# Token-major output path for the sample chunks of the HGRN mixer, with spread queries and an earlier prompt head normalisation

A Trainium2 kernel in raw Bass, reviewed for correctness before it was run.

## The reference

~~~python
import jax, jax.numpy as jnp
from jax import lax
import numpy as np
D_MODEL = 1024
BATCH = 1
SEQ = 512
DEPTH = 2
DEC_BATCH = 8
DEC_SEQ = 4
PAST_LEN = 1024
PAGE_SIZE = 128
HEAD_DIM = 64
N_HEADS_A = 8
N_KV_A = 2
KV_REP = N_HEADS_A // N_KV_A
WINDOW = 128
ROT_DIM = HEAD_DIM // 4
ROPE_THETA = 500000.0
ATTN_SCALE = HEAD_DIM ** -0.5
NEG_INF = -1e30
N_HEADS_B = 4
DK_B = 128
DV_B = 128
HGRN_CHUNK = 64
N_B_LAYERS = (DEPTH + 1) // 2
CONV_W = 31
N_KEYS = 128
N_EXPERTS = N_KEYS * N_KEYS
PEER_HEADS = 8
PEER_TOPK = 16
PEER_DKH = 128
PEER_BLOCK = 256
NORM_EPS = 1e-6
QA = N_HEADS_A * HEAD_DIM
KVA = N_KV_A * HEAD_DIM
QB = N_HEADS_B * DK_B
VB = N_HEADS_B * DV_B
IN0_SPLITS = (QA, QA + KVA, QA + 2 * KVA, QA + 2 * KVA + QB, QA + 2 * KVA + 2 * QB, QA + 2 * KVA + 2 * QB + VB)
IN0_WIDTH = QA + 2 * KVA + 2 * QB + 2 * VB
MIX0_WIDTH = QA + VB
kernel_name = 'hybrid_swa_hgrn2_conformer_peer_step'
def rms_norm(x, g):
    xf = x.astype(jnp.float32)
    y = xf * lax.rsqrt(jnp.mean(xf * xf, axis=-1, keepdims=True) + NORM_EPS)
    return (y * g.astype(jnp.float32)).astype(x.dtype)
def rope_partial(x, pos):
    inv = ROPE_THETA ** (-jnp.arange(0, ROT_DIM, 2, dtype=jnp.float32) / ROT_DIM)
    ang = pos[:, None] * inv[None, :]
    c = jnp.cos(ang)[:, None, :]
    s = jnp.sin(ang)[:, None, :]
    xf = x.astype(jnp.float32)
    half = ROT_DIM // 2
    x1 = xf[..., :half]
    x2 = xf[..., half:ROT_DIM]
    out = jnp.concatenate([x1 * c - x2 * s, x2 * c + x1 * s, xf[..., ROT_DIM:]], axis=-1)
    return out.astype(x.dtype)
def sink_softmax(s, mask, sinks):
    s = jnp.where(mask, s, NEG_INF)
    sk = jnp.broadcast_to(sinks.astype(jnp.float32).reshape(N_KV_A, KV_REP, 1, 1), s.shape[:-1] + (1,))
    p = jax.nn.softmax(jnp.concatenate([s, sk], axis=-1), axis=-1)
    return p[..., :-1]
def swa_prompt(q, k, v, sinks):
    B, T = q.shape[0], q.shape[1]
    nb = T // WINDOW
    qb = q.reshape(B, nb, WINDOW, N_KV_A, KV_REP, HEAD_DIM)
    def with_prev(xb):
        prev = jnp.concatenate([jnp.zeros_like(xb[:, :1]), xb[:, :-1]], axis=1)
        return jnp.concatenate([prev, xb], axis=2)
    kk = with_prev(k.reshape(B, nb, WINDOW, N_KV_A, HEAD_DIM))
    vv = with_prev(v.reshape(B, nb, WINDOW, N_KV_A, HEAD_DIM))
    s = jnp.einsum('bnqgrd,bnkgd->bngrqk', qb, kk, preferred_element_type=jnp.float32) * ATTN_SCALE
    qi = jnp.arange(WINDOW)[:, None]
    ki = jnp.arange(2 * WINDOW)[None, :]
    dist = qi + WINDOW - ki
    blk = jnp.arange(nb)[:, None, None]
    mask = (dist >= 0) & (dist < WINDOW) & ((blk > 0) | (ki >= WINDOW))
    p = sink_softmax(s, mask[None, :, None, None], sinks)
    o = jnp.einsum('bngrqk,bnkgd->bnqgrd', p.astype(v.dtype), vv)
    return o.reshape(B, T, QA)
def swa_decode(q, k, v, k_past, v_past, sinks):
    B, T = q.shape[0], q.shape[1]
    wb = k_past.shape[1]
    kk = jnp.concatenate([k_past.astype(k.dtype), k], axis=1)
    vv = jnp.concatenate([v_past.astype(v.dtype), v], axis=1)
    qg = q.reshape(B, T, N_KV_A, KV_REP, HEAD_DIM)
    s = jnp.einsum('btgrd,bkgd->bgrtk', qg, kk, preferred_element_type=jnp.float32) * ATTN_SCALE
    dist = (wb + jnp.arange(T))[:, None] - jnp.arange(wb + T)[None, :]
    mask = (dist >= 0) & (dist < WINDOW)
    p = sink_softmax(s, mask, sinks)
    o = jnp.einsum('bgrtk,bkgd->btgrd', p.astype(v.dtype), vv).reshape(B, T, QA)
    return o, kk[:, -wb:], vv[:, -wb:]
def hgrn_scan(q, k, i, logf, s0):
    B, H, T = q.shape[0], q.shape[1], q.shape[2]
    C = min(HGRN_CHUNK, T)
    n = -(-T // C)
    pad = n * C - T
    def prep(x):
        x = jnp.pad(x, ((0, 0), (0, 0), (0, pad), (0, 0)))
        return jnp.moveaxis(x.reshape(B, H, n, C, x.shape[-1]), 2, 0)
    tril = jnp.tril(jnp.ones((C, C), dtype=bool))[:, :, None]
    def step(S, xs):
        qc, kc, ic, lc = xs
        b = jnp.cumsum(lc, axis=2)
        o = jnp.einsum('bhtk,bhkv->bhtv', qc * jnp.exp(b), S)
        diff = b[:, :, :, None, :] - b[:, :, None, :, :]
        decay = jnp.where(tril, jnp.exp(jnp.where(tril, diff, 0.0)), 0.0)
        a = jnp.einsum('bhtk,bhtsk,bhsk->bhts', qc, decay, kc)
        o = o + jnp.einsum('bhts,bhsv->bhtv', a, ic)
        bl = b[:, :, -1:, :]
        S = jnp.exp(bl[:, :, 0, :, None]) * S + jnp.einsum('bhsk,bhsv->bhkv', kc * jnp.exp(bl - b), ic)
        return S, o
    S, o = lax.scan(step, s0, (prep(q), prep(k), prep(i), prep(logf)))
    o = jnp.moveaxis(o, 0, 2).reshape(B, H, n * C, i.shape[-1])[:, :, :T]
    return o, S
def even_mixer(h, pos, k_past, v_past, s_past, b_idx, w_in0, attn_q_norm_g, attn_k_norm_g, attn_sinks,
               hgrn_lb, hgrn_o_norm_g, w_out0):
    B, T = h.shape[0], h.shape[1]
    z = h @ w_in0
    qa, ka, va, qb, fb, ib, gb = jnp.split(z, IN0_SPLITS, axis=-1)
    q = rope_partial(rms_norm(qa.reshape(B, T, N_HEADS_A, HEAD_DIM), attn_q_norm_g), pos)
    k = rope_partial(rms_norm(ka.reshape(B, T, N_KV_A, HEAD_DIM), attn_k_norm_g), pos)
    v = va.reshape(B, T, N_KV_A, HEAD_DIM)
    if k_past is None:
        attn = swa_prompt(q, k, v, attn_sinks)
        k_win, v_win = k[:, -WINDOW:], v[:, -WINDOW:]
    else:
        attn, k_win, v_win = swa_decode(q, k, v, k_past, v_past, attn_sinks)
    lb = jnp.cumsum(jax.nn.softmax(hgrn_lb.astype(jnp.float32), axis=0), axis=0)[b_idx].reshape(N_HEADS_B, DK_B)
    fr = fb.astype(jnp.float32).reshape(B, T, N_HEADS_B, DK_B)
    logf = jnp.log(lb + (1.0 - lb) * jax.nn.sigmoid(fr))
    kb = (1.0 - lb) * jax.nn.sigmoid(-fr)
    qh = jax.nn.silu(qb.astype(jnp.float32)).reshape(B, T, N_HEADS_B, DK_B)
    ih = ib.astype(jnp.float32).reshape(B, T, N_HEADS_B, DV_B)
    s0 = jnp.zeros((B, N_HEADS_B, DK_B, DV_B), jnp.float32) if s_past is None else s_past.astype(jnp.float32)
    tr = lambda x: x.transpose(0, 2, 1, 3)
    o, s_new = hgrn_scan(tr(qh), tr(kb), tr(ih), tr(logf), s0)
    o = rms_norm(tr(o), hgrn_o_norm_g) * jax.nn.silu(gb.astype(jnp.float32).reshape(B, T, N_HEADS_B, DV_B))
    hg = o.reshape(B, T, VB).astype(h.dtype)
    out = jnp.concatenate([attn, hg], axis=-1) @ w_out0
    return out, k_win, v_win, s_new.astype(h.dtype)
def conv_mixer(h, buf, conv_w_pw1, conv_b_pw1, conv_w_dw, conv_b_dw, conv_ln_g, conv_ln_b, conv_w_pw2):
    B = h.shape[0]
    a = h @ conv_w_pw1 + conv_b_pw1
    u = a[..., :D_MODEL] * jax.nn.sigmoid(a[..., D_MODEL:])
    if buf is None:
        buf = jnp.zeros((B, CONV_W - 1, D_MODEL), u.dtype)
    up = jnp.concatenate([buf.astype(u.dtype), u], axis=1)
    c = lax.conv_general_dilated(up, conv_w_dw[:, None, :].astype(up.dtype), (1,), 'VALID',
                                 dimension_numbers=('NWC', 'WIO', 'NWC'),
                                 feature_group_count=D_MODEL) + conv_b_dw
    cf = c.astype(jnp.float32)
    mu = jnp.mean(cf, axis=-1, keepdims=True)
    var = jnp.mean(jnp.square(cf - mu), axis=-1, keepdims=True)
    ln = (cf - mu) * lax.rsqrt(var + NORM_EPS) * conv_ln_g.astype(jnp.float32) + conv_ln_b.astype(jnp.float32)
    y = jax.nn.silu(ln).astype(h.dtype) @ conv_w_pw2
    return y, up[:, -(CONV_W - 1):]
def peer(h, w_q, sub_keys, u_tab, v_tab):
    B, T, D = h.shape
    n = B * T
    blk = min(PEER_BLOCK, n)
    nb = -(-n // blk)
    xs = jnp.pad(h.reshape(n, D), ((0, nb * blk - n), (0, 0))).reshape(nb, blk, D)
    def block(xb):
        q = (xb @ w_q).reshape(blk, PEER_HEADS, 2, PEER_DKH)
        sc = jnp.einsum('nhpd,hpkd->nhpk', q, sub_keys, preferred_element_type=jnp.float32)
        sv, si = lax.top_k(sc, PEER_TOPK)
        cand = (sv[:, :, 0, :, None] + sv[:, :, 1, None, :]).reshape(blk, PEER_HEADS, PEER_TOPK * PEER_TOPK)
        cidx = (si[:, :, 0, :, None] * N_KEYS + si[:, :, 1, None, :]).reshape(blk, PEER_HEADS, PEER_TOPK * PEER_TOPK)
        fv, fi = lax.top_k(cand, PEER_TOPK)
        eidx = jnp.take_along_axis(cidx, fi, axis=-1)
        gate = jax.nn.softmax(fv, axis=-1)
        uu = jnp.take(u_tab, eidx, axis=0)
        act = jax.nn.gelu(jnp.einsum('nd,nhed->nhe', xb, uu).astype(jnp.float32), approximate=False)
        vv = jnp.take(v_tab, eidx, axis=0)
        return jnp.einsum('nhe,nhed->nd', (gate * act).astype(xb.dtype), vv)
    y = lax.map(block, xs).reshape(nb * blk, D)[:n]
    return y.reshape(B, T, D)
def trunk(x, pos, k_past, v_past, s_past, conv_past, norm_mix_g, norm_ffn_g, w_in0, attn_q_norm_g,
          attn_k_norm_g, attn_sinks, hgrn_lb, hgrn_o_norm_g, w_out0, conv_w_pw1, conv_b_pw1, conv_w_dw,
          conv_b_dw, conv_ln_g, conv_ln_b, conv_w_pw2, peer_w_q, peer_keys, peer_u, peer_v):
    for l in range(DEPTH):
        h = rms_norm(x, norm_mix_g[l])
        if l % 2 == 0:
            m, k_win, v_win, s_new = even_mixer(h, pos, k_past, v_past, s_past, l // 2, w_in0, attn_q_norm_g,
                                                attn_k_norm_g, attn_sinks, hgrn_lb, hgrn_o_norm_g, w_out0)
        else:
            m, conv_new = conv_mixer(h, conv_past, conv_w_pw1, conv_b_pw1, conv_w_dw, conv_b_dw,
                                     conv_ln_g, conv_ln_b, conv_w_pw2)
        x = x + m.astype(x.dtype)
        x = x + peer(rms_norm(x, norm_ffn_g[l]), peer_w_q[l], peer_keys[l], peer_u[l], peer_v[l]).astype(x.dtype)
    return x, k_win, v_win, s_new, conv_new
def setup_inputs(seed: int = 0) -> dict:
    key = jax.random.key(seed)
    ks = jax.random.split(key, 26)
    f32 = jnp.float32
    nrm = lambda k, shape, scale: jax.random.normal(k, shape, f32) * scale
    return {
        'x_prompt': nrm(ks[0], (BATCH, SEQ, D_MODEL), 1.0),
        'x_sample': nrm(ks[1], (DEC_BATCH, DEC_SEQ, D_MODEL), 1.0),
        'cache_swa_k': nrm(ks[2], (DEC_BATCH, WINDOW, N_KV_A, HEAD_DIM), 1.0),
        'cache_swa_v': nrm(ks[3], (DEC_BATCH, WINDOW, N_KV_A, HEAD_DIM), 1.0),
        'state_hgrn': nrm(ks[4], (DEC_BATCH, N_HEADS_B, DK_B, DV_B), 0.5),
        'state_conv': nrm(ks[5], (DEC_BATCH, CONV_W - 1, D_MODEL), 0.5),
        'norm_mix_g': 1.0 + nrm(ks[6], (DEPTH, D_MODEL), 0.05),
        'norm_ffn_g': 1.0 + nrm(ks[7], (DEPTH, D_MODEL), 0.05),
        'w_in0': nrm(ks[8], (D_MODEL, IN0_WIDTH), D_MODEL ** -0.5),
        'attn_q_norm_g': 1.0 + nrm(ks[9], (HEAD_DIM,), 0.05),
        'attn_k_norm_g': 1.0 + nrm(ks[10], (HEAD_DIM,), 0.05),
        'attn_sinks': nrm(ks[11], (N_HEADS_A,), 0.5),
        'hgrn_lb': nrm(ks[12], (N_B_LAYERS + 1, QB), 0.5),
        'hgrn_o_norm_g': 1.0 + nrm(ks[13], (DV_B,), 0.05),
        'w_out0': nrm(ks[14], (MIX0_WIDTH, D_MODEL), MIX0_WIDTH ** -0.5),
        'conv_w_pw1': nrm(ks[15], (D_MODEL, 2 * D_MODEL), D_MODEL ** -0.5),
        'conv_b_pw1': nrm(ks[16], (2 * D_MODEL,), 0.02),
        'conv_w_dw': nrm(ks[17], (CONV_W, D_MODEL), CONV_W ** -0.5),
        'conv_b_dw': nrm(ks[18], (D_MODEL,), 0.02),
        'conv_ln_g': 1.0 + nrm(ks[19], (D_MODEL,), 0.05),
        'conv_ln_b': nrm(ks[20], (D_MODEL,), 0.02),
        'conv_w_pw2': nrm(ks[21], (D_MODEL, D_MODEL), D_MODEL ** -0.5),
        'peer_w_q': nrm(ks[22], (DEPTH, D_MODEL, PEER_HEADS * 2 * PEER_DKH), D_MODEL ** -0.5),
        'peer_keys': nrm(ks[23], (DEPTH, PEER_HEADS, 2, N_KEYS, PEER_DKH), PEER_DKH ** -0.5),
        'peer_u': nrm(ks[24], (DEPTH, N_EXPERTS, D_MODEL), D_MODEL ** -0.5),
        'peer_v': nrm(ks[25], (DEPTH, N_EXPERTS, D_MODEL), PEER_HEADS ** -0.5),
    }
def reference(x_prompt, x_sample, cache_swa_k, cache_swa_v, state_hgrn, state_conv, norm_mix_g, norm_ffn_g,
              w_in0, attn_q_norm_g, attn_k_norm_g, attn_sinks, hgrn_lb, hgrn_o_norm_g, w_out0, conv_w_pw1,
              conv_b_pw1, conv_w_dw, conv_b_dw, conv_ln_g, conv_ln_b, conv_w_pw2, peer_w_q, peer_keys,
              peer_u, peer_v):
    pos_p = jnp.arange(x_prompt.shape[1], dtype=jnp.float32)
    pos_s = PAST_LEN + jnp.arange(x_sample.shape[1], dtype=jnp.float32)
    y_prompt, k_win_prompt, v_win_prompt, s_hgrn_prompt, conv_buf_prompt = trunk(
        x_prompt, pos_p, None, None, None, None, norm_mix_g, norm_ffn_g, w_in0, attn_q_norm_g,
        attn_k_norm_g, attn_sinks, hgrn_lb, hgrn_o_norm_g, w_out0, conv_w_pw1, conv_b_pw1, conv_w_dw,
        conv_b_dw, conv_ln_g, conv_ln_b, conv_w_pw2, peer_w_q, peer_keys, peer_u, peer_v)
    y_sample, k_win_sample, v_win_sample, s_hgrn_sample, conv_buf_sample = trunk(
        x_sample, pos_s, cache_swa_k, cache_swa_v, state_hgrn, state_conv, norm_mix_g, norm_ffn_g, w_in0,
        attn_q_norm_g, attn_k_norm_g, attn_sinks, hgrn_lb, hgrn_o_norm_g, w_out0, conv_w_pw1, conv_b_pw1,
        conv_w_dw, conv_b_dw, conv_ln_g, conv_ln_b, conv_w_pw2, peer_w_q, peer_keys, peer_u, peer_v)
    return (y_prompt, y_sample, k_win_prompt, v_win_prompt, s_hgrn_prompt, conv_buf_prompt,
            k_win_sample, v_win_sample, s_hgrn_sample, conv_buf_sample)
_drawn_inputs = setup_inputs
def setup_inputs(seed=0):
    import zlib
    import numpy as np
    out = dict(_drawn_inputs(seed))
    spreads = {}
    factors = {'attn_sinks': 4.58, 'conv_b_pw1': 2.703, 'conv_ln_b': 3.026}
    for name, (base, spread) in spreads.items():
        noise = np.random.default_rng([zlib.crc32(name.encode()), seed]).standard_normal(out[name].shape)
        drawn = base * np.exp(spread * noise) if base else spread * noise
        out[name] = __import__('jax').numpy.asarray(drawn.astype(out[name].dtype))
    for name, factor in factors.items():
        out[name] = (out[name] * factor).astype(out[name].dtype)
    return out
~~~

## The kernel before

This version passed the check below.

Parts that the change does not touch are left out, as marked.

~~~python
from contextlib import ExitStack
import concourse.bass as bass
from concourse import mybir
F32 = mybir.dt.float32
F32R = mybir.dt.float32r
U32 = mybir.dt.uint32
ALU = mybir.AluOpType
ACT = mybir.ActivationFunctionType
X = mybir.AxisListType.X
P = 128
D = 1024
KC = D // P
NP, NS, SB, ST = 512, 32, 8, 4
NT = NP + NS
HALF = NT // 2
NTILE = 5
ROWS = [128, 128, 128, 128, 32]
EPS = 1e-6
HD, WIN = 64, 128
HPEER, TOPK, NKEY = 8, 16, 128
NBLK = NP // P
CW = 31
SCALE = HD ** -0.5
CONV_DVE, CONV_PE = (0, 1, 2, 3, 4, 5), (6, 7)
CONV_SPLIT, NSPLIT = 5, 12
FIRST_PACE, PACE = 12, 14
NDIAG, DIAG_AT = 33, 7
NTAP = CW * len(CONV_PE) + NSPLIT
ND, NDB = 384, 3
DENSE, LONE = (0, 1, 2), (4, 3)
NPART = 12
PACK = 32768.0
HEADS = [8, 8, 8, 8, 2]
T_IN, N_IN = 0, 22
T_OUT, N_OUT = 22, 8
T_WQ = [30, 342 - 16]
N_WQ = 16
T_EXP = [46, 342]
N_EXP = 256
T_PW1, T_PW2 = 302, 318
T_UNI = [46, 46 + 128 + 40]
N_TILES = 598
NU = 2 * 16384
LOOK = 4
SLOTS = 8
AHEAD_SLOTS = 4
WQ_SLOTS = 6
IN_SLOTS, IN_LOOK = 3, 2
OUT_SLOTS = (2, 3, 7, 0, 1, 4, 5, 6)
GSLOT = 4
WSLOT = 3
AHEAD, FRONT = 48, 8
POOL_FRONT = 9
ASLOT = 3
# ... lines 55 to 67 left out
EXPERT_ORDER = [(i, v, e) for i, (v, e) in enumerate(expert_order())]
POS_U = {e: i for i, v, e in EXPERT_ORDER if not v}
POS_V = {e: i for i, v, e in EXPERT_ORDER if v}
V_ORDER = [e for i, v, e in EXPERT_ORDER if v]
V_SEQ = {e: v for v, e in enumerate(V_ORDER)}
# ... lines 73 to 76 left out
TILES_AFTER = [{1: 1, 3: 1, 4: 1, 5: 1, 7: 3}.get(_g % 8, 0) for _g in range(ND // 8)]
TILES_AFTER[12] = TILES_AFTER[28] = TILES_AFTER[43] = TILES_AFTER[44] = TILES_AFTER[45] = TILES_AFTER[47] = 0
TILES_BEFORE = [FRONT + sum(TILES_AFTER[:_g]) for _g in range(ND // 8)]
SEL_ORDER = DENSE + LONE
EXP_BEFORE = {5: 0}
ACT_OH = 3
LISTS_AT = 13
SUM_LAG = 3
SEL_AT = {1: (0, 1, 2, 3), 3: (4,), 5: (5,), 6: (6,), 7: (7,), 9: (8, 9, 10), 11: (11,)}
LONE_AT = {1: (0, 1, 2, 3, 4, 5, 6), 2: (7, 8), 3: (9, 10, 11), 5: (12,), 6: (13,), 7: (14,), 9: (15, 16, 17), 11: (18,)}
LONE_EXP = (2, 10)
LONE_LATE = 19
ROW_SLOTS = 5
ROWS4 = 32
N_ROWS = 2 * (ROWS4 + P)
# ... lines 92 to 117 left out
RAW_BEFORE, RAW_COUNT, SLOT_BEFORE = [], [], []
# ... lines 119 to 126 left out
CAND_W = [TOPK // (a + 1) for a in range(TOPK)]
CAND_AT = [sum(CAND_W[:a]) for a in range(TOPK)]
NCAND = sum(CAND_W)
CL = 32
DEC_AT = 19
CHUNKS = [(CL * c, CL) for c in range(NP // CL)] + [(NP + ST * b, ST) for b in range(SB)]
NPC = NP // CL
NCH = len(CHUNKS)
HPART = [(0, NP), (NP, NT)]
TILE_OF = [min(off // P, NBLK) for off, _ in CHUNKS]
FIRST = [TILE_OF.index(b) for b in range(NTILE)]
END = FIRST[1:] + [NCH]
PC = {}
# ... lines 140 to 145 left out
NPAR = _at
CC = {"ident": (0, 128), "ones": (128, 128), "iota": (256, 128), "quad": (384, NS)}
NCON = 384 + NS
MC = {"blk": (0, 128), "rot": (128, 128), "band": (256, 256), "band0": (512, 256), "dec": (768, 132),
      "tri": (900, 128), "tri_s": (1028, NS), "rows": (1060, 8), "rows_s": (1068, 8),
      "cos": (1076, NT), "sin": (1076 + NT, NT)}
NMC = 1076 + 2 * NT
def build(nc, xT, stream, utab, vtab, params, consts, mconsts, reset, keysT, kcacheT, vcache, kvcache_n, state_h, convT,
          yT, kwin_p, vwin_p, hs_p, cb_p, kwin_s, vwin_s, hs_s, cb_s):
    ctx = ExitStack()
    with ctx:
        def sb(name, shape, dt=F32, where=ctx):
            return where.enter_context(nc.sbuf_tensor(name, shape, dt))
        def sem(name):
            return ctx.enter_context(nc.semaphore(name))
# ... lines 161 to 200 left out
        with ExitStack() as z:
# ... lines 202 to 207 left out
            with ExitStack() as zz:
                qbd = sb("qbd", [P, SB, 2, 4, ST], F32, zz)
                pdN = sb("pdN", [ST, 2, P], F32, zz)
            vtok = sb("vtok", [P, NBLK + 1, P], F32, z)
            with ExitStack() as zz:
                pdT = sb("pdT", [P, 2, P], F32, zz)
            kvo = sb("kvo", [P, 3, P], F32, z)
            mc = sb("mc", [P, NMC], F32, z)
            with ExitStack() as zz:
                kcat = sb("kcat", [P, SB, WIN + ST], F32, zz)
                vcat = sb("vcat", [P, SB, P], F32, zz)
            scr = sb("scr", [P, 4, NT], F32, z)
            scr1 = scr[:, :, :].rearrange("p a n -> p (a n)")
            st8 = sb("st8", [P, 2, 16], F32, z)
        t1 = hT1[:, :, :].rearrange("p h n -> p (h n)")
        km = [t1[:, 512 * i:512 * i + 512].rearrange("p (h f) -> p h f", h=4) for i in range(2)]
        vt = [t1[:, 1024 + 512 * i:1536 + 512 * i].rearrange("p (h f) -> p h f", h=4) for i in range(2)]
        am = [am2[:, i, :, :] for i in range(2)]
        sqz = [scr[:, 0, :], scr[:, 1, :]]
        rt, rt2 = scr[:, 2, :], scr[:, 3, :]
        sm = [scr1[:, 512 * i:512 * i + 512].rearrange("p (g k) -> p g k", g=2) for i in range(2)]
        pT = [scr1[:, 1024 + 512 * i:1536 + 512 * i].rearrange("p (a q) -> p a q", a=4) for i in range(2)]
        Sb = [scr1[:, o:o + 512].rearrange("p (h v) -> p h v", h=4) for o in (0, 1536)]
        krz1 = krz[:, :, :].rearrange("p g n -> p (g n)")
        Ssm = [a[:, o:o + 512].rearrange("p (h v) -> p h v", h=4)
               for a, o in ((scr1, 512), (scr1, 1024), (krz1, 0), (krz1, 512))]
        Snew = [state2[:, 0, :].rearrange("p (h v) -> p h v", h=4), state2[:, 1, :].rearrange("p (h v) -> p h v", h=4),
                vT[:, 0:512].rearrange("p (h v) -> p h v", h=4), krp[:, 0:512].rearrange("p (h v) -> p h v", h=4)]
        def mcc(n):
            return mc[:, MC[n][0]:MC[n][0] + MC[n][1]]
        resm = mcc("cos")
        with ExitStack() as z:
            with ExitStack() as zz:
                hf_peer = sb("hf_peer", [P, KC, NT], F32, zz)
            with ExitStack() as zz:
                oh2 = sb("oh2", [P, 2, 8, P], F32, zz)
                oh1 = sb("oh1", [P, 2, 8, P], F32, zz)
            sb("ohpad", [P, KC * NT], F32, z)
            with ExitStack() as zz:
                keys = sb("keys", [P, 16, P], F32, zz)
                qh = sb("qh", [P, 2, NT], F32, zz)
                sc2 = sb("sc2", [P, 4, P], F32, zz)
            with ExitStack() as zz:
                ga = sb("ga", [P, ASLOT, ND], F32, zz)
                pick = sb("pick", [P, 3, 16, NCAND], F32, zz)
            sb("keypad", [P, 16 * P + 2 * NT + 5 * P], F32, z)
            sv = sb("sv", [P, NTILE, 16, 16], F32, z)
# ... lines 255 to 299 left out
        psum = [ctx.enter_context(nc.psum_tensor(f"bank{i}", [P, 2, 512], F32)) for i in range(4)]
        PA, PB = psum[0:2], psum[2:4]
        PCV = PB
# ... lines 303 to 306 left out
        gdram = nc.dram_tensor("gate_matrix", [2, ND // 64, P, NKEY, 64], F32, kind="Internal").ap()
        adram = nc.dram_tensor("units_ahead", [2, AHEAD, P, ND], F32, kind="Internal").ap()
# ... lines 309 to 342 left out
        V = nc.vector
        A = nc.scalar
        T = nc.tensor
# ... lines 346 to 453 left out
        s_vtile = sem("tile_v_ready")
        s_km = sem("chunk_k_ready")
        s_at = sem("tile_scores_done")
        s_am = sem("tile_scores_masked")
        s_oc = sem("chunk_out_done")
        s_oce = sem("tile_out_evacuated")
        s_kv = sem("chunk_kv_done")
        s_S = sem("state_updated")
        s_sl = [sem(f"sample_state_loaded{i}") for i in range(4)]
        s_so = [sem(f"sample_state_stored{i}") for i in range(4)]
        s_hsp = sem("prompt_state_stored")
        s_hsq = sem("head_squares_ready")
        s_hs = sem("head_sum_done")
        s_hr = sem("head_root_ready")
        s_mixf = sem("mixer_out_ready")
        s_sc = sem("key_scores_done")
        s_scf = sem("key_scores_read")
        s_gx = sem("gate_shifted")
        s_ge = sem("gate_exp_ready")
        s_sel = sem("selection_ready")
        s_selT = sem("selection_transposed")
        s_slT = sem("selection_T_ready")
        s_oh = sem("dve_onehots_ready")
        s_oha = sem("act_onehots_ready")
        s_ht = sem("lone_tokens_transposed")
        s_hx = sem("lone_tokens_ready")
        s_row = [sem(f"row{i}_loaded") for i in range(ROW_SLOTS)]
        s_rd = sem("row_consumed")
        s_ag = sem("lone_gelu_ready")
        s_wv = sem("lone_weights_ready")
        s_wh = sem("gated_hi_ready")
# ... lines 485 to 519 left out
        SUMS = [PA[0], PB[0], PA[0], PB[0]]
        def unit_bank(e):
            return PA[0][:, 0, 0:ND] if e == 1 else PB[1][:, (e + 1) % 2, 0:ND]
        HF = [hf_mix, hf_peer, hf_conv, hf_peer]
        GN = ["g_mix0", "g_ffn0", "g_mix1", "g_ffn1"]
        H_EVENT = {"n0": 0, "mix": 1, "n1": 2, "n2": 3, "ln": 4, "n3": 5}
        @block.tensor
        def _(pe):
# ... lines 528 to 532 left out
            def norm_sum(n, k):
# ... lines 534 to 537 left out
                if k == KC - 1:
                    m.then_inc(s_sum, 1)
            def proj(t, first=False, event=None):
                pe.wait_ge(s_lo, t + 1)
                for k in range(KC):
# ... lines 543 to 566 left out
            def kv_tokens():
# ... lines 568 to 572 left out
                T.transpose(PB[0][0:NS, 1, P:2 * P], krp[:, P + NP:P + NT], ident)
                T.transpose(PB[0][0:NS, 1, 2 * P:3 * P], vT[:, NP:NT], ident).then_inc(s_vt, 1)
            def scores(u):
                blk, j = divmod(u, 4)
# ... lines 577 to 617 left out
            def decode_transpose():
# ... lines 619 to 622 left out
                for c in range(2):
                    m = T.transpose(PB[1][0:ST, 0, (2 + c) * P:(3 + c) * P], pd[:, c, WIN:WIN + ST], ident)
                m.then_inc(s_dt, 1)
            def decode_values():
                pe.wait_ge(s_dpt, 1)
                for b in range(SB):
                    q = slice(32 * (b % 4), 32 * (b % 4) + 32)
                    T.matmul(PB[1][:, 1, 32 * b:32 * b + 32], vcat[:, b, :], pdT[:, b // 4, q],
                             start=True, stop=False)
                    m = T.matmul(PB[1][:, 1, 32 * b:32 * b + 32], vnew[:, b, :], pdN[:, b // 4, q],
                                 start=False, stop=True)
                m.then_inc(s_do, 1)
            def tile_scores(b):
                off, R = b * P, ROWS[b]
                if b >= 2:
                    pe.wait_ge(s_km, END[b - 2])
                    pe.wait_ge(s_vtile, b - 1)
                for h in range(4):
                    T.transpose(PA[b % 2][0:R, 0, h * P:(h + 1) * P], hK[:, h, off:off + R], ident)
                for h in range(4):
                    m = T.transpose(PA[b % 2][0:R, 1, h * P:(h + 1) * P], gates[:, 12 + h, off:off + R], ident)
                m.then_inc(s_tr, 1)
                if b >= 2:
                    pe.wait_ge(s_oce, b - 1)
                for h in range(4):
                    m = T.matmul(PB[0][0:R, b % 2, h * P:h * P + R], hK1[:, h, off:off + R],
                                 hQ1[:, h, off:off + R], start=True, stop=True)
                m.then_inc(s_at, 1)
            def tile_out(b):
                R = ROWS[b]
                pe.wait_ge(s_am, b + 1)
                pe.wait_ge(s_vtile, b + 1)
                for h in range(4):
                    T.matmul(PB[0][:, b % 2, h * P:h * P + R], vt[b % 2][0:R, h, :], am[b % 2][0:R, h, 0:R],
                             start=(h == 0), stop=False)
            def chunk_kv(s):
                b = TILE_OF[s]
                R = ROWS[b]
                pe.wait_ge(s_km, s + 1)
                if s == FIRST[b]:
                    pe.wait_ge(s_vtile, b + 1)
                if s >= 2:
                    pe.wait_ge(s_S, s)
                for h in range(4):
                    m = T.matmul(PB[1][:, s % 2, h * P:(h + 1) * P], km[s % 2][0:R, h, :],
                                 vt[b % 2][0:R, h, :], start=True, stop=True)
                m.then_inc(s_kv, 1)
            def chunk_out(s):
                off, C = CHUNKS[s]
                tb = TILE_OF[s]
                b = s - NPC
                st = Sb[s % 2] if b < 0 else Ssm[b % 4]
                if b >= 0:
                    pe.wait_ge(s_sl[b % 4], 16 * (b // 4 + 1))
                else:
                    pe.wait_ge(s_S, s + 1)
                for h in range(4):
                    c = h * P + off - tb * P
                    m = T.matmul(PB[0][:, tb % 2, c:c + C], st[:, h, :], gates[:, 4 + h, off:off + C],
                                 start=False, stop=(s + 1 == END[tb] and h == 3))
                m.then_inc(s_oc, 1)
            def head_sum(i, h):
                a, b = HPART[i]
                e = 4 * i + h
                pe.wait_ge(s_hsq, e + 1)
                if e >= 2:
                    pe.wait_ge(s_hr, e - 1)
                T.matmul(PA[1][:, h % 2, 0:b - a], ones, hK[:, h, a:b], start=True, stop=True)\
                    .then_inc(s_hs, 1)
            def retrieval(l):
                pe.wait_ge(s_keys, 16 * (l + 1))
                ev0 = N_IN + N_WQ * l
                for i in range(N_WQ + 1):
                    if i < N_WQ:
                        if i >= 2:
                            pe.wait_ge(s_ev, ev0 + i - 1)
                        proj(T_WQ[l] + i, i == 0, "n1" if l == 0 else "n3")
                    if i >= 1:
                        q = i - 1
                        pe.wait_ge(s_ev, ev0 + q + 1)
                        if q >= 2:
                            pe.wait_ge(s_scf, (N_WQ + 1) * l + q - 1)
                        for n in range(NBLK):
                            T.matmul(PB[q % 2][:, 0, n * P:(n + 1) * P], qh[:, q % 2, n * P:(n + 1) * P],
                                     keys[:, q, :], start=True, stop=True)
                        g, u = divmod(q, 4)
                        m = T.matmul(PB[0][32 * g:32 * g + 32, 1, u * P:(u + 1) * P], qh[:, q % 2, NP:NT],
                                     keys[:, q, :], start=True, stop=True)
                        m.then_inc(s_sc, 1)
            def lone_tokens(l):
# ... lines 713 to 745 left out
            def experts(l):
# ... lines 747 to 801 left out
                for k in range(KC):
# ... lines 803 to 805 left out
                    for c in range(NDB):
                        T.transpose(out[:, c * P:(c + 1) * P], ysb[:, c, k * P:(k + 1) * P], ident)
                    T.transpose(out[:, 3 * P:4 * P], acc[3][:, k * P:(k + 1) * P], ident).then_inc(s_yt, 1)
            pe.wait_ge(s_con, 16)
            norm(0)
# ... lines 811 to 834 left out
            decode_values()
            pe.wait_ge(s_ev, N_IN)
            pe.wait_ge(s_h, 1)
            pe.wait_ge(s_dend, 2)
            tile_scores(0)
            chunk_kv(0)
            for s in range(NCH):
                b = TILE_OF[s]
                if s == FIRST[b] + 2 and b + 1 < NTILE:
                    tile_scores(b + 1)
                if s + 1 < NCH:
                    chunk_kv(s + 1)
                if s == FIRST[b]:
                    tile_out(b)
                chunk_out(s)
                if 2 <= s - NPC < 6:
                    head_sum(0, s - NPC - 2)
            for h in range(4):
                head_sum(1, h)
            for i in range(N_OUT):
                if i >= 2:
                    pe.wait_ge(s_res, i - 1)
                proj(T_OUT + i, i == 0, "mix")
                if i >= SUM_LAG:
                    norm_sum(1, i - SUM_LAG)
            for k in range(KC - SUM_LAG, KC):
                norm_sum(1, k)
            retrieval(0)
            lone_tokens(0)
            experts(0)
            norm(2)
            for i in range(16):
# ... lines 867 to 913 left out
        def _(act):
            ch = Chain(act, s_a)
            def hi(t):
                b = raw_buffer(t)
                act.wait_ge(s_raw[b], 16 * RAW_COUNT[t])
                if SLOT_BEFORE[t] is not None:
                    act.wait_ge(s_used, SLOT_BEFORE[t] + 1)
                A.activation(ring_hi[:, ring_slot(t), :], raw[b][:], ACT.Copy).then_inc(s_hi, 1)
            def norm(n, tiles=()):
                if n == 2:
# ... lines 924 to 935 left out
                for k in range(KC):
                    act.wait_ge(s_hf, 8 * n + k + 1)
                    A.activation(hh[:, k, :], HF[n][:, k, :], ACT.Copy).then_inc(s_hh, 1)
            def evac(t, out, fn=ACT.Copy):
                act.wait_ge(s_used, t + 1)
                A.activation(tok2(out), both(PA[t % 2]), fn).then_inc(s_ev, 1)
# ... lines 942 to 990 left out
            def select_exp(l, i):
                H = HEADS[SEL_ORDER[i]]
                act.wait_ge(s_gx, NTILE * l + i + 1)
                A.activation(sel[:, 2, 0:H, :], r16[:, 0:H, :], ACT.Exp).then_inc(s_ge, 1)
            def experts(l):
# ... lines 996 to 1004 left out
                def gated_hi(v):
# ... lines 1006 to 1009 left out
                    src = gv if e < AHEAD else ga
                    A.activation(wh[:, v % WSLOT, :], src[:, e % ASLOT, :], ACT.Copy).then_inc(s_wh, 1)
                def tile_step(i):
                    for j in range(ready_by(i - 1) if i else 3, ready_by(i)):
# ... lines 1014 to 1091 left out
            for k in range(KC):
                act.wait_ge(s_x[k], 16)
                A.activation(HF[0][:, k, :], xt[:, k, :], ACT.Square).then_inc(s_sq, 1)
            act.dma_start(mc[:], mconsts).then_inc(s_mc, 16)
            act.dma_start(kwin_s[:, 0:WIN - ST, :], kvcache_n[0, :, ST:WIN, :]).then_inc(s_out, 16)
            act.dma_start(vwin_s[:, 0:WIN - ST, :], kvcache_n[1, :, ST:WIN, :]).then_inc(s_out, 16)
            for t in range(IN_LOOK):
                hi(t)
            norm(0)
            for m in range(N_IN):
# ... lines 1102 to 1127 left out
                if m == 7:
# ... lines 1129 to 1136 left out
                    ch.sync()
                    act.dma_start(kwin_p, kvo[:, 0, :]).then_inc(s_out, 16)
                    act.dma_start(vwin_p, vtok[:, 4, :]).then_inc(s_out, 16)
                    act.dma_start(kwin_s[:, WIN - ST:WIN, :], kvo[0:NS, 1, :]).then_inc(s_out, 16)
                    act.dma_start(vwin_s[:, WIN - ST:WIN, :], kvo[0:NS, 2, :]).then_inc(s_out, 16)
                if m >= 8:
                    for u in (2 * (m - 8), 2 * (m - 8) + 1):
# ... lines 1144 to 1152 left out
                if m == 14:
                    act.wait_ge(s_hd, 2)
                    A.activation(hQ1[:, :, :], hT1[:, :, :], ACT.Exp).then_inc(s_ha, 1)
                    A.activation(hK1[:, :, :], hT1[:, :, :], ACT.Exp, scale=-1.0).then_inc(s_ha, 1)
                if m == 16:
                    act.wait_ge(s_ha, 3)
                    A.activation(hT1[:, :, :], gates[:, 0:4, :], ACT.Exp).then_inc(s_ha, 1)
                    ch.done(A.activation(
                        hD[:, :, 0:NPC], gates[:, 0:4, 0:NP].rearrange("p h (c t) -> p h c t", t=CL)[:, :, :, CL - 1],
# ... lines 1162 to 1168 left out
                if m == DEC_AT:
                    act.wait_ge(s_dvt, 1)
                    A.activation(vnew[:, :, :], PB[1][0:ST, :, :].rearrange("p a (b f) -> p (a b) f", b=4), ACT.Copy)\
                        .then_inc(s_dv, 1)
                    act.wait_ge(s_dnm, 1)
# ... lines 1174 to 1177 left out
                if m == DEC_AT + 1:
                    act.wait_ge(s_out, 16 * 6)
                    act.wait_ge(s_dt, 1)
                    ch.done(A.activation(pdT[:, :, :], PB[1][:, 0, 0:2 * P].rearrange("p (c q) -> p c q", c=2),
                                         ACT.Copy))
                    ch.sync()
                    A.activation(pdN[:, :, :], PB[1][0:ST, 0, 2 * P:4 * P].rearrange("p (c q) -> p c q", c=2),
                                 ACT.Copy).then_inc(s_dpt, 1)
            act.wait_ge(s_do, 1)
            for g in range(2):
                r = slice(64 * g, 64 * g + 64)
                o = PB[1][r, 1, 0:256].rearrange("p (b g r t) -> p g r b t", b=8, g=2, r=4)[:, g]
                A.activation(zq[r, 0:4, NP:NT].rearrange("p r (b t) -> p r b t", b=8), o, ACT.Copy)\
                    .then_inc(s_dend, 1)
            act.wait_ge(s_used, N_IN)
            def tile_out(b):
                R = ROWS[b]
                act.wait_ge(s_oc, END[b])
                A.activation(hO[:, :, b * P:b * P + R],
                             PB[0][:, b % 2, :].rearrange("p (h t) -> p h t", h=4)[:, :, 0:R], ACT.Copy)\
                    .then_inc(s_oce, 1)
            def squares(i):
                a, b = HPART[i]
                act.wait_ge(s_oce, NBLK + i)
                for h in range(4):
                    A.activation(hK[:, h, a:b], hO[:, h, a:b], ACT.Square).then_inc(s_hsq, 1)
            def head_root(i, h):
                a, b = HPART[i]
                act.wait_ge(s_hs, 4 * i + h + 1)
                A.activation(hQ1[:, h, a:b], PA[1][:, h % 2, 0:b - a], ACT.Sqrt, bias=eps, scale=1.0 / P)\
                    .then_inc(s_hr, 1)
            for s in range(NCH):
                b, c = TILE_OF[s], s - FIRST[TILE_OF[s]]
                R = ROWS[b]
                if c == 0:
                    act.wait_ge(s_tr, b + 1)
                    if b >= 2:
                        act.wait_ge(s_oc, END[b - 2])
                    A.activation(vt[b % 2][0:R, :, :],
                                 PA[b % 2][0:R, 1, :].rearrange("p (h f) -> p h f", h=4), ACT.Copy)\
                        .then_inc(s_vtile, 1)
                if s >= 2:
                    act.wait_ge(s_kv, s - 1)
                A.activation(km[s % 2][0:R, :, :], PA[b % 2][0:R, 0, :].rearrange("p (h f) -> p h f", h=4),
                             ACT.Copy, scale=mcc("rows" if b < NBLK else "rows_s")[0:R, c:c + 1])\
                    .then_inc(s_km, 1)
                if s == 0:
                    act.wait_ge(s_dend, 2)
                if 1 <= s <= 4:
                    A.activation(hh[:, s - 1, :], zq[:, s - 1, :], ACT.Copy).then_inc(s_hh, 1)
                if s == 6:
                    hi(T_OUT)
                if c == 1 and b >= 1:
                    tile_out(b - 1)
                if c == 1 and b == NBLK:
                    squares(0)
                if s - NPC >= 4:
                    head_root(0, s - NPC - 4)
            tile_out(NTILE - 1)
            squares(1)
            for h in range(4):
                head_root(1, h)
            act.wait_ge(s_kv, NCH)
            act.wait_ge(s_at, NTILE)
            act.wait_ge(s_S, NCH + 1)
            for i in range(2):
                act.wait_ge(s_so[i], 16 * (SB // 4))
            for t in range(T_OUT + 1, T_OUT + 3):
                hi(t)
            for h in range(4):
                act.wait_ge(s_mixf, 4 + h + 1)
                A.activation(hh[:, 4 + h, :], hO[:, h, :], ACT.Copy).then_inc(s_hh, 1)
            act.wait_ge(s_hl, 16)
            for i in range(3, N_OUT):
# ... lines 1252 to 1281 left out
            act.wait_ge(s_conv, 16 * KC)
            act.dma_start(cb_p.rearrange("(k p) n -> p k n", p=P), up[:, :, NP:NP + CW - 1]).then_inc(s_out, 16)
            for k in range(KC):
                act.dma_start(cb_s[k * P:(k + 1) * P], us[:, k, :, ST:ST + CW - 1]).then_inc(s_out, 16)
            for k in range(KC):
                act.wait_ge(s_cen, k + 1)
# ... lines 1288 to 1290 left out
            for k in range(KC):
                act.wait_ge(s_ln, k + 1)
                A.activation(cv[:, k, :], cv[:, k, :], ACT.Silu, bias=pc("lnb", k)).then_inc(s_si, 1)
                if k:
                    act.wait_ge(s_si, k)
                    A.activation(hh[:, k - 1, :], cv[:, k - 1, :], ACT.Copy).then_inc(s_hh, 1)
            act.wait_ge(s_si, KC)
            A.activation(hh[:, KC - 1, :], cv[:, KC - 1, :], ACT.Copy).then_inc(s_hh, 1)
            for t in range(T_PW2 + 2, T_PW2 + KC):
                hi(t)
            act.wait_ge(s_out, 16 * 15)
            retrieval(1)
            experts(1)
            for k in range(KC):
                act.wait_ge(s_ya, (KC + 1) + k + 2)
                act.dma_start(yT[k * P:(k + 1) * P, :], xt[:, k, :]).then_inc(s_out, 16)
            act.wait_ge(s_out, 16 * (2 + 4 + 9 + KC))
        @block.vector
        def _(dve):
# ... lines 1310 to 1435 left out
            def shifted(l, i):
                H = HEADS[SEL_ORDER[i]]
# ... lines 1438 to 1444 left out
            def chosen(l, i):
                n = SEL_ORDER[i]
                H = HEADS[n]
# ... lines 1448 to 1466 left out
            def select(l, i, part):
                n = SEL_ORDER[i]
                H = HEADS[n]
# ... lines 1470 to 1520 left out
            def experts(l):
# ... lines 1522 to 1608 left out
                V.tensor_tensor(xt[:, :, NP:NT], xt[:, :, NP:NT],
                                PB[1][:, 0, 0:NS * KC].rearrange("p (k t) -> p k t", k=KC), ALU.add).then_inc(s_ya, 1)
                for k in range(KC):
                    dve.wait_ge(s_yt, (KC + 1) * l + k + 2)
# ... lines 1613 to 1618 left out
            ch.step(V.memset(krz[:, :, :], 0.0))
            V.memset(vtok[:, 0, :], 0.0).then_inc(s_pad, 1)
            dve.wait_ge(s_par, 16)
            for k in range(KC):
# ... lines 1623 to 1716 left out
            ch.step(V.memset(qbd[:, :, :, :, :], 0.0))
            ch.done(V.tensor_copy(kcat[:, :, WIN:WIN + ST], krp[:, P + NP:P + NT].rearrange("p (b t) -> p b t", b=SB)))
            for g in range(2):
                r = slice(64 * g, 64 * g + 64)
                for j in range(4):
                    ch.done(V.tensor_copy(qbd[r, :, g, j, :], zq[r, j, NP:NT].rearrange("p (b t) -> p b t", b=SB)))
            ch.sync()
            V.memset(small[:, 2:3], 0.0).then_inc(s_dq, 1)
            dve.wait_ge(s_ds, 1)
            ch.step(V.scalar_tensor_tensor(out=pd[:, :, :], in0=PB[0][:, :, 0:WIN + ST], scalar=SCALE,
                                           in1=mcc("dec").unsqueeze(1).to_broadcast([P, 2, WIN + ST]),
                                           op0=ALU.mult, op1=ALU.add))
            st = st8[:, 0, :]
            ch.step(V.tensor_reduce(st[:, 0:2], pd[:, :, :], X, ALU.max))
            ch.step(V.tensor_scalar(st[:, 0:2], st[:, 0:2], pc("sinkd"), None, ALU.max))
            ch.step(V.tensor_scalar(st[:, 2:4], st[:, 0:2], -1.0, None, ALU.mult))
            V.tensor_scalar(st[:, 4:6], st[:, 2:4], pc("sinkd"), None, ALU.add).then_inc(s_dnm, 1)
            dve.wait_ge(s_de, 1)
            ch.step(V.tensor_tensor(st[:, 10:12], st[:, 6:8], st[:, 8:10], ALU.add))
            ch.step(V.reciprocal(st[:, 12:14], st[:, 10:12]))
            ch.step(V.tensor_scalar(pd[:, 0, :], pd[:, 0, :], st[:, 12:13], None, ALU.mult))
            V.tensor_scalar(pd[:, 1, :], pd[:, 1, :], st[:, 13:14], None, ALU.mult).then_inc(s_dp, 1)
            dve.wait_ge(s_ha, 6)
            ch.step(V.tensor_tensor(hK[:, :, :], hK[:, :, :], hT1[:, :, :], ALU.mult))
            dve.wait_ge(s_used, N_IN)
            for a in am:
                ch.done(V.memset(a, 0.0))
            ch.sync()
            dve.wait_ge(s_do, 1)
            V.memset(Sb[0], 0.0).then_inc(s_S, 1)
            V.memset(small[:, 4:5], 0.0).then_inc(s_h, 1)
            def mask(b):
                R = ROWS[b]
                dve.wait_ge(s_at, b + 1)
                if b >= 2:
                    dve.wait_ge(s_oc, FIRST[b - 2] + 1)
                if b == NBLK:
                    ch.step(V.memset(am[b % 2][0:R, :, 0:R], 0.0))
                tri = mcc("tri" if b < NBLK else "tri_s")[0:R, :].bitcast(U32)
                V.copy_predicated(am[b % 2][0:R, :, 0:R], tri.unsqueeze(1).to_broadcast([R, 4, R]),
                                  PB[0][0:R, b % 2, :].rearrange("p (h t) -> p h t", h=4)[:, :, 0:R])\
                    .then_inc(s_am, 1)
            def head_norm(i, h):
                a, b = HPART[i]
                root_h, out = hQ1[:, h, a:b], hO[:, h, a:b]
                dve.wait_ge(s_hr, 4 * i + h + 1)
                ch.step(V.reciprocal(root_h, root_h))
                ch.step(V.scalar_tensor_tensor(out=out, in0=out, scalar=pc("og"), in1=root_h,
                                               op0=ALU.mult, op1=ALU.mult))
                V.tensor_tensor(out, out, gates[:, 8 + h, a:b], ALU.mult).then_inc(s_mixf, 1)
            mask(0)
            for s in range(1, NCH + 1):
                if s >= 1:
                    q = s - 1
                    bq = q - NPC
                    dve.wait_ge(s_kv, q + 1)
                    src = Sb[q % 2] if bq < 0 else Ssm[bq % 4]
                    dst = Sb[(q + 1) % 2] if bq < 0 else Snew[bq % 4]
                    if bq >= 4:
                        dve.wait_ge(s_so[bq % 4], 16 * (bq // 4))
                    elif bq >= 0:
                        dve.wait_ge(s_sl[bq % 4], 16)
                    if bq >= 4:
                        dve.wait_ge(s_sl[bq % 4], 32)
                    if bq < 0 and q >= 1:
                        dve.wait_ge(s_oc, q)
                        dve.wait_ge(s_S, q + 1)
                    for h in range(4):
                        m = V.scalar_tensor_tensor(out=dst[:, h, :], in0=src[:, h, :], scalar=hD[:, h, q:q + 1],
                                                   in1=PB[1][:, q % 2, h * P:(h + 1) * P],
                                                   op0=ALU.mult, op1=ALU.add)
                    m.then_inc(s_S, 1)
                    if 4 <= q < 8:
                        lo_parts([zq[:, q - 4, :]], "mix", q - 4)
                    if q < NPC and q == FIRST[TILE_OF[q]] + 2:
                        mask(TILE_OF[q] + 1)
                    if bq >= 4:
                        head_norm(0, bq - 4)
            for h in range(4):
                head_norm(1, h)
            lo_parts([hO[:, h, :] for h in range(4)], "mix", 4)
            def residual(t0, base):
                for i in range(KC):
                    dve.wait_ge(s_used, t0 + i + 1)
                    V.tensor_tensor(tok2(xt[:, i, :]), tok2(xt[:, i, :]), both(PA[(t0 + i) % 2]), ALU.add)\
                        .then_inc(s_res, 1)
            residual(T_OUT, 0)
            retrieval(0)
            experts(0)
            norm(2)
            ch.done(V.memset(up[:, :, 0:CW - 1], 0.0))
            def glu(m):
                dve.wait_ge(s_used, T_PW1 + 2 * m + 1)
                dve.wait_ge(s_sg, m + 1)
                pa = pw1_bank(T_PW1 + 2 * m)
                for o, i0, i1 in ((up[:, m, CW - 1:CW - 1 + HALF], pa[:, 0, 0:HALF], sg[:, m % 2, 0:HALF]),
                                  (up[:, m, CW - 1 + HALF:CW - 1 + NP], pa[:, 1, 0:NP - HALF],
                                   sg[:, m % 2, HALF:NP]),
                                  (us[:, m, :, CW - 1:CW - 1 + ST],
                                   pa[:, 1, NP - HALF:HALF].rearrange("p (b t) -> p b t", b=SB),
                                   sg[:, m % 2, NP:NT].rearrange("p (b t) -> p b t", b=SB))):
                    V.scalar_tensor_tensor(out=o, in0=i0, scalar=pc("b1", m), in1=i1,
                                           op0=ALU.add, op1=ALU.mult).then_inc(s_u, 1)
            def sample_taps():
# ... lines 1821 to 1832 left out
                V.tensor_tensor(cv[:, :, NP:NT], cv[:, :, NP:NT],
                                pc("bdw", 0, KC).unsqueeze(2).to_broadcast([P, KC, NS]), ALU.add).then_inc(s_cvs, 1)
            glu(0)
            n_glu, n_tap, next_glu, left = 1, 0, FIRST_PACE, list(CONV_DVE)
# ... lines 1837 to 1884 left out
        def _(pool):
# ... lines 1886 to 1920 left out
            for b in range(SB):
                pool.wait_ge(s_S, 2 + NPC + b)
                if b + 4 < SB:
                    pool.wait_ge(s_oc, NPC + b + 1)
                    load_state(b + 4)
                pool.dma_start(hs_s[b].rearrange("h k v -> k h v"), Snew[b % 4]).then_inc(s_so[b % 4], 16)
            pool.dma_start(hs_p.rearrange("h k v -> k h v"), Sb[NPC % 2]).then_inc(s_hsp, 16)
            for i in range(4):
                pool.wait_ge(s_so[i], 16 * (SB // 4))
            pool.wait_ge(s_hsp, 16)
            lo_run(T_OUT + 1, T_OUT + N_OUT)
# ... lines 1932 to 1945 left out
            pool.wait_ge(s_res, 9)
            pool.wait_ge(s_out, 16 * 15)
            pool.dma_start(keys[:, :, :], keysT[1]).then_inc(s_keys, 16)
            lo_run(T_WQ[1], T_WQ[1] + N_WQ + POOL_FRONT)
            gather_rows(1)
_OUTS = [("yT", (D, NT)), ("kwin_p", (P, P)), ("vwin_p", (P, P)), ("s_p", (4, P, P)), ("cb_p", (D, CW - 1)),
         ("kwin_s", (SB, WIN, P)), ("vwin_s", (SB, WIN, P)), ("s_s", (SB, 4, P, P)), ("cb_s", (D, SB, CW - 1))]
def kernel(**inputs):
# ... lines 1954 to 2019 left out
    posn = np.concatenate([np.arange(NP), np.tile(1024 + np.arange(ST), SB)]).astype(f32)
# ... lines 2021 to 2039 left out
    for n, a in arrays.items():
        a = np.ascontiguousarray(a)
        feed[f"in_{n}"] = a
        args.append(nc.dram_tensor(f"in_{n}", a.shape, _mybir.dt.from_np(a.dtype), kind="ExternalInput").ap())
    for n, shape in _OUTS:
        args.append(nc.dram_tensor(f"out_{n}", shape, _mybir.dt.float32, kind="ExternalOutput").ap())
# ... lines 2046 to 2054 left out
~~~

## The change

The eight sample chunks multiply four query columns per head against a 128-wide state, which leaves the state as the stationary operand. The change makes a zero-padded query block of 32 columns stationary and streams the state, so all samples accumulate into one [32, 512] token-major PSUM bank. That bank is copied to `orow`, transposed back by four small matmuls and placed in `hO`. The padded blocks `qz` reuse the mask columns `band`/`band0` and `vtok[:, 0:4, :]`, and the prompt's head sums, roots and norms move one chunk earlier.

~~~diff
--- before.py
+++ after.py
@@ -235,8 +235,11 @@
                 vT[:, 0:512].rearrange("p (h v) -> p h v", h=4), krp[:, 0:512].rearrange("p (h v) -> p h v", h=4)]
         def mcc(n):
             return mc[:, MC[n][0]:MC[n][0] + MC[n][1]]
         resm = mcc("cos")
+        qz = [mc[:, MC["band"][0] + P * i:MC["band"][0] + P * i + P].rearrange("p (h t) -> p h t", h=4)
+              for i in range(4)] + [vtok[:, i, :].rearrange("p (h t) -> p h t", h=4) for i in range(4)]
+        orow = hK1[0:NS, :, :].rearrange("p h n -> p (h n)")[:, 0:512]
         with ExitStack() as z:
             with ExitStack() as zz:
                 hf_peer = sb("hf_peer", [P, KC, NT], F32, zz)
             with ExitStack() as zz:
@@ -465,8 +468,11 @@
         s_hsq = sem("head_squares_ready")
         s_hs = sem("head_sum_done")
         s_hr = sem("head_root_ready")
         s_mixf = sem("mixer_out_ready")
+        s_qz = sem("sample_queries_spread")
+        s_orow = sem("sample_out_rows_ready")
+        s_ort = sem("sample_out_transposed")
         s_sc = sem("key_scores_done")
         s_scf = sem("key_scores_read")
         s_gx = sem("gate_shifted")
         s_ge = sem("gate_exp_ready")
@@ -652,10 +658,14 @@
                 R = ROWS[b]
                 pe.wait_ge(s_am, b + 1)
                 pe.wait_ge(s_vtile, b + 1)
                 for h in range(4):
-                    T.matmul(PB[0][:, b % 2, h * P:h * P + R], vt[b % 2][0:R, h, :], am[b % 2][0:R, h, 0:R],
-                             start=(h == 0), stop=False)
+                    if b < NBLK:
+                        T.matmul(PB[0][:, b % 2, h * P:h * P + R], vt[b % 2][0:R, h, :], am[b % 2][0:R, h, 0:R],
+                                 start=(h == 0), stop=False)
+                    else:
+                        T.matmul(PB[0][0:R, b % 2, h * P:(h + 1) * P], am[b % 2][0:R, h, 0:R], vt[b % 2][0:R, h, :],
+                                 start=(h == 0), stop=False)
             def chunk_kv(s):
                 b = TILE_OF[s]
                 R = ROWS[b]
                 pe.wait_ge(s_km, s + 1)
@@ -675,12 +685,18 @@
                 if b >= 0:
                     pe.wait_ge(s_sl[b % 4], 16 * (b // 4 + 1))
                 else:
                     pe.wait_ge(s_S, s + 1)
+                if b == 0:
+                    pe.wait_ge(s_qz, 1)
                 for h in range(4):
                     c = h * P + off - tb * P
-                    m = T.matmul(PB[0][:, tb % 2, c:c + C], st[:, h, :], gates[:, 4 + h, off:off + C],
-                                 start=False, stop=(s + 1 == END[tb] and h == 3))
+                    if b < 0:
+                        m = T.matmul(PB[0][:, tb % 2, c:c + C], st[:, h, :], gates[:, 4 + h, off:off + C],
+                                     start=False, stop=(s + 1 == END[tb] and h == 3))
+                    else:
+                        m = T.matmul(PB[0][0:NS, tb % 2, h * P:(h + 1) * P], qz[b][:, h, :], st[:, h, :],
+                                     start=False, stop=(s + 1 == END[tb] and h == 3))
                 m.then_inc(s_oc, 1)
             def head_sum(i, h):
                 a, b = HPART[i]
                 e = 4 * i + h
@@ -846,10 +862,16 @@
                     chunk_kv(s + 1)
                 if s == FIRST[b]:
                     tile_out(b)
                 chunk_out(s)
-                if 2 <= s - NPC < 6:
-                    head_sum(0, s - NPC - 2)
+                if 1 <= s - NPC < 5:
+                    head_sum(0, s - NPC - 1)
+            pe.wait_ge(s_orow, 1)
+            pe.wait_ge(s_oce, NBLK)
+            for h in range(4):
+                m = T.matmul(PB[0][:, 1, h * NS:(h + 1) * NS], orow[:, h * P:(h + 1) * P], ident[0:NS, 0:NS],
+                             start=True, stop=True)
+            m.then_inc(s_ort, 1)
             for h in range(4):
                 head_sum(1, h)
             for i in range(N_OUT):
                 if i >= 2:
@@ -1192,11 +1214,17 @@
             act.wait_ge(s_used, N_IN)
             def tile_out(b):
                 R = ROWS[b]
                 act.wait_ge(s_oc, END[b])
-                A.activation(hO[:, :, b * P:b * P + R],
-                             PB[0][:, b % 2, :].rearrange("p (h t) -> p h t", h=4)[:, :, 0:R], ACT.Copy)\
-                    .then_inc(s_oce, 1)
+                if b < NBLK:
+                    A.activation(hO[:, :, b * P:b * P + R],
+                                 PB[0][:, b % 2, :].rearrange("p (h t) -> p h t", h=4)[:, :, 0:R], ACT.Copy)\
+                        .then_inc(s_oce, 1)
+                else:
+                    A.activation(orow, PB[0][0:NS, b % 2, :], ACT.Copy).then_inc(s_orow, 1)
+                    act.wait_ge(s_ort, 1)
+                    A.activation(hO[:, :, NP:NT], PB[0][:, 1, 0:4 * NS].rearrange("p (h t) -> p h t", h=4),
+                                 ACT.Copy).then_inc(s_oce, 1)
             def squares(i):
                 a, b = HPART[i]
                 act.wait_ge(s_oce, NBLK + i)
                 for h in range(4):
@@ -1230,10 +1258,10 @@
                 if c == 1 and b >= 1:
                     tile_out(b - 1)
                 if c == 1 and b == NBLK:
                     squares(0)
-                if s - NPC >= 4:
-                    head_root(0, s - NPC - 4)
+                if 3 <= s - NPC < 7:
+                    head_root(0, s - NPC - 3)
             tile_out(NTILE - 1)
             squares(1)
             for h in range(4):
                 head_root(1, h)
@@ -1737,8 +1765,17 @@
             ch.step(V.tensor_scalar(pd[:, 0, :], pd[:, 0, :], st[:, 12:13], None, ALU.mult))
             V.tensor_scalar(pd[:, 1, :], pd[:, 1, :], st[:, 13:14], None, ALU.mult).then_inc(s_dp, 1)
             dve.wait_ge(s_ha, 6)
             ch.step(V.tensor_tensor(hK[:, :, :], hK[:, :, :], hT1[:, :, :], ALU.mult))
+            dve.wait_ge(s_out, 16 * 6)
+            ch.done(V.memset(mc[:, MC["band"][0]:MC["band"][0] + 4 * P], 0.0))
+            ch.step(V.memset(vtok[:, 0:4, :], 0.0))
+            for b in range(SB):
+                q = slice(NP + ST * b, NP + ST * b + ST)
+                m = V.tensor_copy(qz[b][:, :, ST * b:ST * b + ST], gates[:, 4:8, q])
+                if b < SB - 1:
+                    ch.done(m)
+            m.then_inc(s_qz, 1)
             dve.wait_ge(s_used, N_IN)
             for a in am:
                 ch.done(V.memset(a, 0.0))
             ch.sync()
@@ -1789,10 +1826,10 @@
                     if 4 <= q < 8:
                         lo_parts([zq[:, q - 4, :]], "mix", q - 4)
                     if q < NPC and q == FIRST[TILE_OF[q]] + 2:
                         mask(TILE_OF[q] + 1)
-                    if bq >= 4:
-                        head_norm(0, bq - 4)
+                    if 3 <= bq < 7:
+                        head_norm(0, bq - 3)
             for h in range(4):
                 head_norm(1, h)
             lo_parts([hO[:, h, :] for h in range(4)], "mix", 4)
             def residual(t0, base):
~~~

## The check

The check is the build for the chip, then a run in the instruction-level simulator with its race detector on. The run must end, and the outputs must be finite and agree with the reference within bounds. The ways it can end:

A. it passes
B. a data race: two accesses to the same memory (SBUF, PSUM or DRAM) that nothing orders, a PSUM bank conflict among them
C. a semaphore race: a wait that different increments can meet, or an increment or clear that is not ordered with a wait and can change what the wait sees
D. deadlock or hang: instructions wait on each other for ever, whether the build finds the cycle, the simulator stops, or the run times out
E. NaN or inf turns up in an output or on the way
F. wrong values: finite, but they differ from the reference by more than the check allows
G. a read of memory that was never written or still holds another tile's data, or an access out of bounds
H. the build refuses the kernel: no space, an operand or instruction that the hardware rules do not allow, or a check of the builder such as low-precision accumulation
I. the chip stops the program with an error

## The review, before the run

**Least trusted: the storage of `qz`.** Blocks 4 to 7 of `qz` are `vtok[:, 0:4, :]`. `vtok` is allocated straight after a closed inner `ExitStack` that held `qbd` and `pdN`.

- `qbd` is [P, 8, 2, 4, 4], which is 256 fp32 or 1 KiB per partition.
- `pdN` is [4, 2, 128], which is another 1 KiB.
- With stack allocation, `vtok[:, 0:2]` lies on `qbd` and `vtok[:, 2:4]` lies on `pdN`. Only `vtok[:, 4]`, the block that is stored, stays clear.
- `pdT` lies on `kvo` in the same way, which is why ACT waits `s_out, 16 * 6` before it writes `pdT`.

**Who uses `pdN`.**
- ACT writes it at `m == DEC_AT + 1`, after `act.wait_ge(s_dt, 1)`, and signals `s_dpt`.
- PE reads it in `decode_values()`, which is issued after the input projections and ends with `s_do`.

**What orders the new DVE writes against that.**
- DVE increments `s_dp`, waits `s_ha, 6`, multiplies `hK`, waits `s_out, 16 * 6`, then runs `V.memset(vtok[:, 0:4, :], 0.0)` and the eight copies.
- The chain for `pdN` is `s_dp` → `decode_transpose` → `s_dt` → ACT write → `s_dpt` → `decode_values` → `s_do`. It starts at an increment DVE has already made.
- DVE's own `dve.wait_ge(s_do, 1)` comes only after the `am` memsets, below the new block.
- `s_out` at 96 covers two early cache copies and four window stores from `m == 7`. It says nothing about decode values.
- The visible `s_ha` increments are at m = 14 and 16. The rest are hidden, but ACT itself first waits `s_do` after its whole `m` loop, so they should not carry that order.

The memset and the copies for samples 6 and 7 are therefore unordered with ACT's write of `pdN` and PE's read of it, on partitions 0 to 3. Depending on timing, `pdN` is zeroed before use or `qz` receives probabilities. `qbd` itself is safe, since DVE has waited `s_ds`.

**`band` and `band0`.** The range 256..767 of `mc` is exactly 512 columns. The uses of these columns as masks are on DVE, before this point. `rows`, `tri` and `cos` are outside it.

**Tile 4 in PSUM.** `tile_out(4)` writes `PB[0][0:32, 0, :]`; its first matmul clears the bits of quadrant 0 and the other heads overwrite. The Trainium skill's PSUM page gives a zero region of one bank by the written quadrants, so all 512 columns are defined. `am.T @ vt` and `qz.T @ state` both give [token, v], and the zero columns of `qz` add nothing to other samples.

**Transpose back.** PE waits `s_orow, 1` and `s_oce, NBLK` before it writes `PB[0]` bank 1, so tile 3 is evacuated. ACT waits `s_ort, 1` before reading. `squares(1)` waits `s_oce, 5`, and five increments exist.

**`orow` in `hK1`.** ACT writes it after `s_oc` reaches 24, past the last `tile_scores` read. An alias of `hK1` with `hO` would matter, but its allocation is not shown.

**Moved head sums.** `head_sum(0, 0..3)` run at s = 17..20, roots at 19..22, norms at q = 19..22. `squares(0)` is at ACT s = 17, before `km(18)`, which PE needs for `chunk_kv(18)`. `head_sum(0, 2)` at s = 19 needs one root, done in ACT's s = 19. `head_sum(0, 3)` needs two, done in ACT's s = 20. The DVE state update precedes `head_norm` in each trip, so no cycle forms.

**New semaphores.** `s_qz`, `s_orow` and `s_ort` each get one increment and are waited at 1. ACT issues the next `s_out` DMAs only after its own wait `s_out, 16 * 6`, so the wait at 96 is unambiguous.

Chances: A 7%, B 83%, C 1%, D 2%, E 1%, F 4%, G 1%, H 1%, I 0%.

Forecast: B.

## The result

The version failed with a data race.

~~~text
RaceCondition: Single-core race (core 0)
WRITE(pdN) without proper synchronization with prior op WRITE(vtok) which is DVE instruction #255, but this WRITE is only synchronized with DVE instructions through #252.
Prior Instruction I-26699 : DVE Memset out=[dt.float32@vtok_set:[[640, 128], [1, 512]]] mode=Const constant=0  update:S[dve_chain]++1
Current Instruction I-21240 : ACT Activation wait:S[act_chain]>=46 out=[dt.float32@pdN_set:[[256, 4], [1, 256]]] in=[dt.float32@bank3_set+256:[[1024, 4], [1, 256]], 0, 1, 0] func=ActivationFunctionType.Copy  update:S[decode_probs_T_ready]++1
~~~

## The repair

A later version passed the same check. Against the failing version:

~~~diff
--- before.py
+++ after.py
@@ -1761,18 +1761,19 @@
             V.tensor_scalar(st[:, 4:6], st[:, 2:4], pc("sinkd"), None, ALU.add).then_inc(s_dnm, 1)
             dve.wait_ge(s_de, 1)
             ch.step(V.tensor_tensor(st[:, 10:12], st[:, 6:8], st[:, 8:10], ALU.add))
             ch.step(V.reciprocal(st[:, 12:14], st[:, 10:12]))
             ch.step(V.tensor_scalar(pd[:, 0, :], pd[:, 0, :], st[:, 12:13], None, ALU.mult))
             V.tensor_scalar(pd[:, 1, :], pd[:, 1, :], st[:, 13:14], None, ALU.mult).then_inc(s_dp, 1)
             dve.wait_ge(s_ha, 6)
             ch.step(V.tensor_tensor(hK[:, :, :], hK[:, :, :], hT1[:, :, :], ALU.mult))
             dve.wait_ge(s_out, 16 * 6)
+            dve.wait_ge(s_do, 1)
             ch.done(V.memset(mc[:, MC["band"][0]:MC["band"][0] + 4 * P], 0.0))
             ch.step(V.memset(vtok[:, 0:4, :], 0.0))
             for b in range(SB):
                 q = slice(NP + ST * b, NP + ST * b + ST)
                 m = V.tensor_copy(qz[b][:, :, ST * b:ST * b + ST], gates[:, 4:8, q])
                 if b < SB - 1:
                     ch.done(m)
             m.then_inc(s_qz, 1)
             dve.wait_ge(s_used, N_IN)
~~~

## Why

**The shared storage.** `qbd` and `pdN` are allocated in an inner `ExitStack` that closes before `vtok` is allocated, so `vtok` reuses their bytes.

- `qbd` is [P, 8, 2, 4, 4], which is 256 fp32 words per partition.
- `pdN` is [4, 2, 128], which is another 256 words, on partitions 0 to 3.
- With the two placed one after the other, `vtok[:, 0:2, :]` lies on `qbd` and `vtok[:, 2:4, :]` lies on `pdN`.

The message does not print addresses. It does confirm an overlap, because it reports `WRITE(pdN)` against `WRITE(vtok)`.

**The fault.** The change stores `qz[4]` to `qz[7]` in `vtok[:, i, :]` and clears them with `ch.step(V.memset(vtok[:, 0:4, :], 0.0))`. The message shows that write as 128 partitions of 512 words with a row step of 640. The older owner of those bytes is still live at that point.

DVE finishes the decode softmax with the `tensor_scalar` on `pd[:, 1, :]`, which signals `s_dp`. That lets PE run `decode_transpose`, which signals `s_dt`. ACT then writes `pdT`, writes `pdN` and signals `s_dpt`. PE reads `pdN` in `decode_values` and signals `s_do`.

DVE does not wait for any visible part of this chain before the new memset. It waits `s_ha, 6`, multiplies `hK`, waits `s_out, 16 * 6`, and clears. Its `dve.wait_ge(s_do, 1)` stands further down, after the `am` memsets.

**The numbers in the message.** Counting back over the printed compute instructions, the `vtok` memset is #255, the `mc` memset #254, the `hK` multiply #253 and the `tensor_scalar` that signals `s_dp` #252. ACT's knowledge of DVE therefore ends at `s_dp`, as the message says: "only synchronized with DVE instructions through #252". This count assumes that waits and chain steps take no number. The lines of `Chain` and the head of `decode_transpose` are left out.

**The waits that do not help.** `s_out` at 96 counts two early cache copies and four window stores, so it says nothing about `pdN`. Any order through `s_ha` would have to come from increments in left-out lines, and the report shows that no such order covers this pair.

**The repair.** Its one added line is `dve.wait_ge(s_do, 1)` before both memsets. The last matmul of `decode_values` raises `s_do`, after PE has waited `s_dpt`, which ACT's write of `pdN` raises. The memset and the copies into `qz` are thus ordered after both ACT's write and PE's read.

This cures the fault and does not merely silence the check, since the bytes now have one owner at a time. That line is the only difference, and the later version passed, so it decides. The older wait on `s_do` below is now redundant. The `mc` memset, now behind the wait too, is not part of the report.

No cycle arises. `decode_values` depends on `s_dp`, which DVE has already raised. The old `s_do` wait stood a little lower on the same engine, and of the instructions now held behind the new wait only `s_qz` is new for PE, which waits for it in `chunk_out`, after `decode_values`.

**What is not settled.** The message holds one report. Whether the simulator would also have reported the memset or the `qz` copies against PE's read of `pdN`, and what values this run would have produced, is not run.

## On a chip

It can do harm on a chip, depending on timing: if the memset comes first, `pdN` overwrites the zero columns of `qz[6]` and `qz[7]` on partitions 0 to 3 and sample outputs go wrong. If it comes between ACT's write and PE's read, the decode attention loses probabilities, finite and without an error in either case. This rests on the code and on the Trainium skill's "Trainium Architecture — The Big Picture", which says engines run in parallel and unsynchronised access to the same memory is a real hazard; not run on a chip.

## The review in hindsight

The review was right in letter and in cause. The deciding step was to ask what else owns the bytes of `vtok`: it sized `qbd` and `pdN`, placed `pdN` under `vtok[:, 2:4]`, and followed `s_dp` to `s_do` to find DVE's only wait on that chain below the new memset. The message names that pair, and its #252 matches the remark that the chain "starts at an increment DVE has already made".

One step is thinner than it reads: "ACT itself first waits `s_do` after its whole `m` loop, so they should not carry that order". As far as the printed lines go, this shows that `s_ha` cannot carry order from PE's read. It does not rule out an `s_ha` increment on ACT after the write of `pdN`, which would have ordered that write. Those lines are left out above, and the report settles the point. By the printed lines, the memset would have stayed unordered with PE's read either way.

## What to carry to other kernels

When a change gives a buffer a second use, list every tensor that shares its bytes, including those of inner allocation scopes that have closed, not only the readers of the buffer's own name. For each, find the last access on every engine and DMA queue, and check that the new writer is ordered after its completion, for example by a semaphore which that access raises. A wait that stands later on the same engine does not protect an earlier write, and a wait on DMA completions does not stand in for a compute reader unless those DMAs were themselves issued after that reader had finished.
